# A change to a kernel

A Trainium2 kernel in raw Bass. Each change is traced through the code before it is run; then its result is given, and at the end why.

## The inputs

From the reference program:

~~~python
D_MODEL = 2048
BATCH = 1
SEQ = 256
DEPTH = 1
PLE_DIM = 256
N_HEADS = 16
HEAD_DIM = 128
D_ATTN = N_HEADS * HEAD_DIM
D_RNN = ((4 * D_MODEL // 3 + 255) // 256) * 256
N_RNN_BLOCKS = 16
RNN_BLOCK = D_RNN // N_RNN_BLOCKS
CONV_WIDTH = 4
LRU_C = 8.0
D_FF = ((8 * D_MODEL + 3 * 256 - 1) // (3 * 256)) * 256
Q_BLOCK = 128
EPS = 1e-6
IN_WIDTHS = (D_RNN, D_RNN, D_ATTN, D_ATTN, D_ATTN, D_MODEL, D_MODEL)
D_IN = sum(IN_WIDTHS)
IN_SPLIT_POINTS = tuple(int(v) for v in np.cumsum(IN_WIDTHS)[:-1])
DEPTH_2 = 2
D_MIX = D_MODEL
A_HEADS = 4
A_HEAD_DIM = 128
A_QK_HALF = A_HEAD_DIM // 2
D_A = A_HEADS * A_HEAD_DIM
B_HEADS = 8
B_HEAD_DIM = 128
D_B = B_HEADS * B_HEAD_DIM
DILATED_PATTERNS = ((128, 1), (512, 4), (2048, 16))
D_C = D_MIX - D_A - D_B
CONV_WIDTH_2 = 31
BLOCK = 128
N_BUCKETS = 32
MAX_DISTANCE = 2048
N_ATTN_HEADS = A_HEADS + B_HEADS
ALPHA = (2 * DEPTH_2) ** 0.25
BETA = (8 * DEPTH_2) ** -0.25
EPS_2 = 1e-5
D_IN_2 = sum(IN_SIZES)
def setup_inputs(seed=0):
    out = dict(first_inputs(seed))
    for name, value in second_inputs(seed + 1).items():
        if name != "x":
            out[name + "_2"] = value
    return out
def setup_inputs(seed=0):
    import zlib
    import numpy as np
    out = dict(_drawn_inputs(seed))
    spreads = {}
    factors = {'g_mix': 5.259,
     'b_rg_a': 8.0,
     'b_rg_x': 8.0,
     'q_gain': 8.0,
     'k_gain': 8.0,
     'g_ffn': 4.262,
     'g_ple': 27.907,
     'diff_lambda_2': 6.755,
     'diff_head_gain_2': 43.367,
     'conv_b_2': 8.0,
     'conv_ln_g_2': 41.856,
     'conv_ln_b_2': 38.124}
    for name, (base, spread) in spreads.items():
        noise = np.random.default_rng([zlib.crc32(name.encode()), seed]).standard_normal(out[name].shape)
        drawn = base * np.exp(spread * noise) if base else spread * noise
        out[name] = __import__('jax').numpy.asarray(drawn.astype(out[name].dtype))
    for name, factor in factors.items():
        out[name] = (out[name] * factor).astype(out[name].dtype)
    return out
~~~

## The kernel

This version passes the check below. Parts that the changes do not touch are left out, as marked.

~~~python
import numpy as np
from contextlib import ExitStack
from collections import namedtuple
import concourse.bass as bass
from concourse import mybir
STOP = None
P = 128
T = 256
NB = T // P
D = 2048
DC = D // P
RNN = 2816
# ... lines 13 to 19 left out
COLS = 256
SLOTS = 4
UK = 4
# ... lines 23 to 53 left out
    after = np.tril(np.ones((P, P), np.float32), -1)
    ones = np.ones((P, P), np.float32)
    before = np.triu(np.ones((P, P), np.float32), 1)
# ... lines 57 to 135 left out
def program(nc, A, turns, real):
# ... lines 137 to 142 left out
    with ctx:
        def sb(name, shape, dt=fp):
            return ctx.enter_context(nc.sbuf_tensor(name, shape, dt))
        RAW = sb("RAW", [P, SLOTS, UK, COLS])
# ... lines 147 to 160 left out
        MATS = sb("MATS", [P, 3 * P])
# ... lines 162 to 168 left out
        IDENT, AFTER, ONES = (MATS[:, P * i:P * i + P] for i in range(3))
# ... lines 170 to 193 left out
        V = AL[:, 20 * 2 * T:22 * 2 * T].rearrange("p (b n) -> p b n", b=NB)
# ... lines 195 to 197 left out
        H_V = F[:, 0:1024].rearrange("p (b n) -> p b n", b=NB)
# ... lines 199 to 227 left out
        STATS = F[:, 512:512 + 60].rearrange("p (b g n) -> p b g n", b=NB, n=6)
        MOM = F[:, 576:576 + 2 * NB].rearrange("p (b n) -> p b n", b=NB)
        IRM, IRR, IRT, NMR = (F[:, 584 + NB * q:584 + NB * q + NB] for q in range(4))
# ... lines 231 to 233 left out
        OUTV = MIXf.rearrange("p (b d) -> p b d", b=NB)
# ... lines 235 to 331 left out
                    ahead[0] = 1
        NAMES = ["raw0", "raw1", "raw2", "raw3",
                 "hi", "lo",
                 "unit",
                 "evac",
                 "op",
                 "x_in0", "x_in1", "x_in2", "x_in3", "mats", "g_in", "vecs", "lam", "keep", "p_in", "tab", "strip", "tb", "out",
                 "tp",
                 "gain",
                 "tpd",
                 "xr",
                 "turned_x", "kept_x",
                 "half",
                 "rows_in",
                 "moments",
                 "rooted", "normed", "normed_p",
                 "turned_n",
                 "sq",
                 "ss",
                 "act",
                 "dve",
                 "scores",
                 "later",
                 "rms", "rms_read",
                 "heads",
                 "turned_h", "kept_h",
                 "scores2", "turned", "heads2",
                 "copies",
                 "sum", "sumsq",
                 "final", "gained", "mixed", "final_a",
                 "chain",
                 "achain",
                 "ready",
                 "strip0", "strip1", "strip2", "strip3", "strip4", "strip5", "strip6", "strip7",
                 "gh",
                 "acc",
                 "glu",
                 "taps",
                 "conv",
                 "wiped",
                 "xc",
                 "bd",
                 "bdd",
                 ]
        Semaphores = namedtuple("Semaphores", NAMES)
        s = Semaphores(*(ctx.enter_context(nc.semaphore("s_" + name)) for name in NAMES))
        raw_sems = [s.raw0, s.raw1, s.raw2, s.raw3]
        x_sems = [s.x_in0, s.x_in1, s.x_in2, s.x_in3]
        strip_sems = [s.strip0, s.strip1, s.strip2, s.strip3, s.strip4, s.strip5, s.strip6, s.strip7]
        strips, users = gate_tiles()
        last_user = [max(j for j in range(RC) if i in users[j]) for i in range(RC)]
        block = ctx.enter_context(nc.Block())
        def pair(X, i):
            return X[:, 2 * i:2 * i + 2, :] if isinstance(i, int) else X[:, bass.ds(2 * i, 2), :]
        def quarters(ap):
            return ap.rearrange("p (a n) -> p a n", n=P)
        def hi2(X, i, base=0):
            if isinstance(i, int):
                return X[:, base + 2 * i:base + 2 * i + 2, 0:T]
            return X[:, bass.ds(2 * i + base, 2), 0:T]
        def lo2(X, i, base=0):
            if isinstance(i, int):
                return X[:, base + 2 * i:base + 2 * i + 2, T:2 * T]
            return X[:, bass.ds(2 * i + base, 2), T:2 * T]
        def load_vectors(pool):
            row = VEC_ROWS[0][1]
            for name, rows in VEC_ROWS[1:]:
                src = A[name].rearrange("a k (c p) -> (a k c) p", p=P) if len(A[name].shape) == 3 else \
                    A[name].rearrange("a (c p) -> (a c) p", p=P)
                at = 0
                while at < rows:
                    r = (row + at) % P
                    m = min(rows - at, P - r)
                    t = (row + at) // P
                    pool.dma_start(RT[r:r + m, P * t:P * t + P], src[at:at + m, :]).then_inc(s.vecs, 16)
                    at += m
                row += rows
            pool.dma_start(KEEP, A["c_keep"]).then_inc(s.keep, 16)
            pool.dma_start(Fv[:, NB * D:NB * D + 512],
                         A["diff_lambda_2"].rearrange("l a d -> (l a d)").partition_broadcast(P)).then_inc(s.lam, 16)
        @block.sync
        def _(sp):
            c = Counts(sp, "sp", turns, real)
            sp.dma_start(RT[0:DC, 0:P], A["g_mix"].rearrange("a (c p) -> (a c) p", p=P)).then_inc(s.g_in, 16)
            def load_x(h):
                part = slice(D // 4 * h, D // 4 * (h + 1))
                sp.dma_start(F[:, 0:NB * D].rearrange("p (b d) -> p b d", b=NB)[:, :, part],
                             A["x"][0].rearrange("(b p) d -> p b d", p=P)[:, :, part]).then_inc(x_sems[h], 16)
            def load(grp, i):
                col = grp.col + grp.step * i if grp.step else grp.col
                cols = slice(col, col + grp.cols) if isinstance(col, int) else bass.ds(col, grp.cols)
                for k, nk in grp.units():
                    u = c.n.get("unit", 0)
                    if c.n.get("unit", 0) < DC // UK:
                        load_x(u)
                    if u >= SLOTS:
                        sp.wait_ge(s.lo, c.value("unit", 1 - SLOTS))
                    raw = RAW[:, u % SLOTS, :, :].rearrange("p (a b) c -> p a (b c)", a=grp.uk)
                    sp.dma_start(raw[:, 0:nk, :], grp.W[:, k:k + nk, cols])\
                        .then_inc(raw_sems[u % SLOTS], 16)
                    c.add("unit")
            for ph in phases:
                def turn(i):
                    for grp in ph.body:
                        load(grp, i)
                if ph.n:
                    turn(0)
                    c.loop(1, ph.n, turn)
            def store(b, g):
                sp.dma_start(A["out"][0, P * b:P * b + P, 512 * g:512 * g + 512],
                             OUTV[:, b, 512 * g:512 * g + 512]).then_inc(s.out, 16)
            sp.wait_ge(s.final, 1)
            store(0, 3)
            sp.wait_ge(s.final_a, 1)
            store(0, 0)
            sp.wait_ge(s.final, 2)
            store(1, 0)
            sp.wait_ge(s.final, 3)
            store(1, 1)
            sp.wait_ge(s.final_a, 2)
            store(0, 1)
            sp.wait_ge(s.final, 4)
            store(1, 2)
            sp.wait_ge(s.final_a, 3)
            store(0, 2)
            sp.wait_ge(s.final, 5)
            store(1, 3)
            sp.wait_ge(s.out, 16 * 4 * NB)
        @block.gpsimd
        def _(pool):
            def low_part(u):
                slot = u % SLOTS
                pool.wait_ge(s.hi, u + 1)
                if u:
                    pool.wait_ge(s.lo, u)
                nc.gpsimd.tensor_tensor(WL[:, slot, :, :], RAW[:, slot, :, :], WH[:, slot, :, :].bitcast(fp),
                                        ALU.subtract).then_inc(s.lo, 1)
                pool.wait_ge(s.lo, u + 1)
            load_vectors(pool)
            n = 0
            for i, (j0, pieces) in enumerate(strips):
                if i == 0:
                    pool.wait_ge(s.evac, GATES_FROM)
                if i >= 8:
                    pool.wait_ge(s.bd, last_user[i - 8] + 1)
                nc.gpsimd.memset(BDS[:, i % 8, :, :], 0.0).then_inc(s.wiped, 1)
                pool.wait_ge(s.wiped, i + 1)
                for n, r0, r1 in pieces:
                    at = RB * n - P * j0
                    for m, w in enumerate((A["w_rg_a"], A["w_rg_x"])):
                        pool.dma_start(BDS[r0 - P * i:r1 - P * i, i % 8, m, at:at + RB],
                                       w[0, n, r0 - RB * n:r1 - RB * n, :]).then_inc(strip_sems[i % 8], 16)
            for n in range(RC // 2):
                pool.wait_ge(s.evac, GROUPS_BEFORE_G_R + n + 1)
                par = (GROUPS_BEFORE_G_R + n) % 2
                nc.gpsimd.tensor_tensor(pair(XC, n), pair(XC, n), G[:, par, :, :], ALU.mult).then_inc(s.gh, 1)
                pool.wait_ge(s.gh, n + 1)
            pool.wait_ge(s.tpd, TPD_STRIP)
            pool.dma_start(strip_dram, MIXf[0:HEADS2, 3500:3884]).then_inc(s.strip, 16)
            pool.wait_ge(s.strip, 16)
            for h in range(HEADS2):
                pool.dma_start(rows_dram[h], strip_dram[h].partition_broadcast(P)).then_inc(s.copies, 16)
                pool.wait_ge(s.copies, 16 * (h + 1))
                rows = rows_dram[h]
                toeplitz = bass.AP(tensor=rows.tensor, offset=rows.offset + P - 1, ap=[[383, P], [1, T]])
                pool.dma_start(AB[:, h, :], toeplitz).then_inc(s.tb, 16)
                pool.wait_ge(s.tb, 16 * (h + 1))
            for u in pool_units["ple"]:
                low_part(u)
            n = 0
            for l in range(2 if not STOP else 0):
                pool.wait_ge(s.glu, l + 1)
                for tap in range(TAPS2 - POOL_TAPS, TAPS2):
                    for h in range(2):
                        opening = tap == TAPS2 - POOL_TAPS
                        for ch in (2 * h, 2 * h + 1):
                            to = CB[:, ch, :] if opening else PT[ch % 2]
                            ins = nc.gpsimd.tensor_scalar(to, HC[:, ch, tap + 2:tap + 2 + T],
                                                          vec("conv_dw_2", (l * TAPS2 + tap) * CONVC + ch), None,
                                                          ALU.mult)
                        n += 1
                        ins.then_inc(s.taps, 1)
                        pool.wait_ge(s.taps, n)
                        if not opening:
                            for ch in (2 * h, 2 * h + 1):
                                ins = nc.gpsimd.tensor_tensor(CB[:, ch, :], CB[:, ch, :], PT[ch % 2], ALU.add)
                            n += 1
                            ins.then_inc(s.taps, 1)
                            pool.wait_ge(s.taps, n)
                for u in pool_units[f"diffb{l}"]:
                    low_part(u)
                if l == 0:
                    for b in range(NB):
                        pool.wait_ge(s.rooted, b + 1)
                        for g in (2, 3):
                            y = OUTV[:, b, 512 * g:512 * g + 512]
                            nc.gpsimd.tensor_scalar(y, y, MOM[:, b, 0:1], IRR[:, b:b + 1], ALU.subtract, ALU.mult)\
                                .then_inc(s.normed_p, 1)
                            pool.wait_ge(s.normed_p, 2 * b + g - 1)
        strip_due = []
        _c = [0] * 8
        for i, (j0, pieces) in enumerate(strips):
            _c[i % 8] += 32 * len(pieces)
            strip_due.append(_c[i % 8])
        @block.scalar
        def _(act):
            c = Counts(act, "act", turns, real)
            def done(ins):
                ins.then_inc(s.achain, 1)
                act.wait_ge(s.achain, c.next("achain"))
            def split(grp, some=slice(None)):
                for nk in grp.fills()[some]:
# ... lines 544 to 547 left out
                    nc.scalar.activation(WH[:, u % SLOTS, 0:nk, :], RAW[:, u % SLOTS, 0:nk, :], ACT.Copy)\
# ... lines 549 to 564 left out
            def heads_root():
                from_dve()
                for b in range(NB):
# ... lines 568 to 769 left out
            def first_squares(h):
                for n in (2 * h, 2 * h + 1):
                    act.wait_ge(x_sems[n], 16)
                for b in range(NB):
# ... lines 774 to 777 left out
            def first_inverse(last):
                done(last)
                for b in range(NB):
                    last = nc.scalar.activation(der(D_SS + b), der(D_SS + b), ACT.Identity, bias=der(D_R + b))
                done(last)
                done(nc.scalar.activation(der(D_R, NB), der(D_SS, NB), ACT.Ln, scale=1.0 / D, bias=EPS))
                nc.scalar.activation(der(D_MS, NB), der(D_SS, NB), ACT.Identity, scale=1.0 / D, bias=EPS)
                nc.scalar.activation(der(D_R, NB), der(D_R, NB), ACT.Exp, scale=-0.5).then_inc(s.act, 1)
# ... lines 786 to 790 left out
            def tables():
# ... lines 792 to 795 left out
                act.dma_start(RT[:, 3072:3584].rearrange("p (b d) -> p b d", b=NB),
# ... lines 797 to 982 left out
            def post_outb(i, j, l):
# ... lines 984 to 991 left out
                if l and j == 2:
                    for b in range(NB):
                        rows_root()
                    for n in range(3):
                        act.wait_ge(s.mixed, n + 1)
                        nc.scalar.activation(OUTV[:, 0, 512 * n:512 * n + 512], PX[:, n, :], ACT.Copy)\
                            .then_inc(s.final_a, 1)
            def rows_root():
                act.wait_ge(s.moments, c.next("moments"))
                b = (c.n["moments"] - 1) % NB
# ... lines 1002 to 1023 left out
            act.dma_start(MATS[:, :], A["c_mats"]).then_inc(s.mats, 16)
            act.wait_ge(s.mats, 16)
            nc.scalar.activation(YH[:, 21, 0:2 * P], MATS[:, P:3 * P], ACT.Copy)
# ... lines 1027 to 1107 left out
        def _(dve):
# ... lines 1109 to 1114 left out
            def split(grp, some=slice(None)):
                for n in range(len(grp.units()))[some]:
# ... lines 1117 to 1126 left out
                    V_.tensor_tensor(WL[:, u % SLOTS, 0:nk, :], RAW[:, u % SLOTS, 0:nk, :],
# ... lines 1128 to 1161 left out
            def heads_normed(grp):
                par = c.n.get("group", 0) % 2
                from_act()
                r = der(D_RED + 8, 8).rearrange("p (b h) -> p b h", b=NB)
                done(V_.tensor_tensor(r, r, der(D_R, NB).unsqueeze(2).broadcast_to([P, NB, 4]), ALU.mult))
# ... lines 1167 to 1175 left out
            def heads_values(grp):
                par = c.n.get("group", 0) % 2
                dve.wait_ge(s.unit, c.next("seen", grp.seen))
                for b in range(NB):
# ... lines 1180 to 1422 left out
            def first_diagonal():
                inverse_root(der(D_MS, NB), der(D_R, NB), der(D_SS, NB))
                V_.scalar_tensor_tensor(der(D_MS, NB), der(D_R, NB), 1.0 / P, der(D_R, NB), ALU.mult, ALU.mult)
                for b in range(NB):
                    ins = V_.tensor_scalar(Gf[:, 1, P * b:P * b + P], IDENT, der(D_R + b), None, ALU.mult)
# ... lines 1428 to 1720 left out
            def rows_sum(grp, b, g):
# ... lines 1722 to 1724 left out
                y = OUTV[:, b, at:at + grp.cols]
# ... lines 1726 to 1732 left out
            def rows_stats(grp, b, g):
                return V_.bn_stats(STATS[:, b, g, :], OUTV[:, b, grp.col:grp.col + grp.cols])
            def rows_done(grp, g):
                dve.wait_ge(s.unit, c.next("seen", grp.seen))
                dve.wait_ge(s.kept_x, c.next("kept_x", grp.cols // COLS))
                for b in range(NB):
                    ins = rows_sum(grp, b, g)
                rows_read(grp, ins)
                for b in range(NB):
# ... lines 1742 to 1754 left out
            def rows_out(b, n):
                cols = slice(512 * n, 512 * n + 512)
                y = OUTV[:, b, cols]
# ... lines 1758 to 1760 left out
            def rows_gained():
                dve.wait_ge(s.rows_in, 32)
                for n in range(3):
                    cols = slice(512 * n, 512 * n + 512)
                    ins = V_.tensor_tensor(GAINED[:, n, :], OUTV[:, 0, cols], LN_G[:, cols], ALU.mult)
                done(ins)
            def rows_diagonals():
                done(V_.scalar_tensor_tensor(NMR[:, 0:1], MOM[:, 0, 0:1], -1.0, IRR[:, 0:1], ALU.mult, ALU.mult))
                V_.tensor_scalar(BY_ROOT, IDENT, IRR[:, 0:1], None, ALU.mult)
                V_.tensor_scalar(BY_MEAN, IDENT, NMR[:, 0:1], None, ALU.mult).then_inc(s.gained, 1)
# ... lines 1771 to 1783 left out
            def rows_normed(b, n):
                y = OUTV[:, b, 512 * n:512 * n + 512]
# ... lines 1786 to 1834 left out
            def derive_rest():
# ... lines 1836 to 1841 left out
                lam = Fv[:, NB * D:NB * D + 512].rearrange("p (g two d) -> p g two d", two=2, d=64)
# ... lines 1843 to 1918 left out
        def _(pe):
# ... lines 1920 to 1949 left out
            def rows_group(grp, fresh=(), mid=None, halves=False):
# ... lines 1951 to 1954 left out
                for half in range(NB if halves else 1):
                    for n, (k0, nk) in enumerate(units):
# ... lines 1957 to 1962 left out
                        for kk in range(nk):
# ... lines 1964 to 1966 left out
                            for b in (half,) if halves else range(NB):
# ... lines 1968 to 1971 left out
                        if not halves or half == NB - 1:
# ... lines 1973 to 1980 left out
            def turn_x(q):
                for n in (q, q + 1):
                    if n >= 2:
                        pe.wait_ge(s.kept_x, c.next("kept_x"))
                    for e in range(2):
                        for b in range(NB):
                            at = T * e + P * b
                            last = nc.tensor.transpose(PX[:, n % 2, at:at + P],
                                                       XRES[:, 2 * n + e, P * b:P * b + P], IDENT)
# ... lines 1990 to 1996 left out
            def turn_heads():
# ... lines 1998 to 2001 left out
                for b in range(NB):
                    for h in range(4):
                        at = T * (h % 2) + P * b
                        last = nc.tensor.transpose(PX[:, 2 + h // 2, at:at + P],
                                                   H_N[:, 2 * b + h // 2, P * (h % 2):P * (h % 2) + P], IDENT)
# ... lines 2007 to 2037 left out
            def rows_of_inverse():
                ready()
                for b in range(NB):
                    last = mm(PX[:, 0, P * b:P * b + P], ONES, Gf[:, 1, P * b:P * b + P], start=True, stop=True)
                last.then_inc(s.ss, 1)
            def vectors():
                pe.wait_ge(s.vecs, 16 * VEC_DMAS)
                pe.wait_ge(s.xr, DC // 4)
                for t in range(VEC_TILES):
                    m = min(P, VEC_N - P * t)
                    last = nc.tensor.transpose(PX[:, 2 + t // 4, P * (t % 4):P * (t % 4) + m],
                                               RT[0:m, P * t:P * t + P], IDENT[0:m, 0:m])
# ... lines 2050 to 2080 left out
            def after_gu0(i, j):
                if not (isinstance(i, int) and i == 0):
                    return
                if j == 0:
                    sum_acc(s.ss)
                    pe.wait_ge(s.p_in, 16)
                    for k in range(2):
                        for b in range(NB):
                            at = T * k + P * b
                            last = nc.tensor.transpose(PX[:, 1, at:at + P],
                                                       RT[:, 3072 + T * b + P * k:3072 + T * b + P * k + P], IDENT)
# ... lines 2092 to 2109 left out
            def pt_soft(comps):
                ready()
                for h in range(2):
                    x = S4[:, comps * h, :]
                    for to, frm in ((0, 0), (P, P), (2 * P, 2 * P)):
                        last = nc.tensor.transpose(PX[:, h, to:to + P], x[:, frm:frm + P], IDENT)
# ... lines 2116 to 2158 left out
            def turn_normed(q, halves):
                for b in halves:
# ... lines 2161 to 2164 left out
                    for e in range(2):
                        at, frm = T * e + P * b, P * (2 * q + e)
                        last = nc.tensor.transpose(PX[:, q % 4, at:at + P], OUTV[:, b, frm:frm + P], IDENT)
                return last
            def turn_pairs(q):
                for n in (q, q + 1):
                    turn_normed(n, range(NB)).then_inc(s.turned_n, 1)
# ... lines 2172 to 2180 left out
            def after_outb1(i, j):
                if j == 2:
                    pe.wait_ge(s.gained, 1)
                    for n in range(3):
# ... lines 2185 to 2187 left out
                        mm(PX[:, n, :], IDENT, LN_B[:, cols], start=False, stop=True).then_inc(s.mixed, 1)
# ... lines 2189 to 2193 left out
            def first_transposes(q):
# ... lines 2195 to 2199 left out
                for e in range(2):
                    for b in range(NB):
                        at = T * e + P * b
                        src = D * b + P * (2 * q + e)
                        last = nc.tensor.transpose(PX[:, q % 4, at:at + P], Fv[:, src:src + P], IDENT)
                last.then_inc(s.tp, 1)
            def keep_warm(par, n):
                for _ in range(n):
                    nc.tensor.transpose(PG[:, 2 * par, 0:P], IDENT, IDENT)
# ... lines 2209 to 2212 left out
            pe.wait_ge(s.g_in, 16)
            nc.tensor.transpose(PG[:, 3, 0:DC], RT[0:DC, 0:P], IDENT[0:DC, 0:DC]).then_inc(s.gain, 1)
# ... lines 2215 to 2258 left out
    data = {name: np.ascontiguousarray(inputs[name]) for name in _INS}
# ... lines 2260 to 2271 left out
~~~

## The check

Each version is built for the chip and then run in the instruction-level simulator with its race detector on. The run must end, and the outputs must be finite and agree with the reference within bounds. A version can fail by a data race, a semaphore race, a deadlock, NaN or inf, wrong values, a read of memory that it has not written, or a refusal by the build. The simulator fills memory that was never written with NaN and refuses most reads of bytes that still belong to an earlier tile.

## Change 1, to the kernel above

~~~diff
--- before.py
+++ after.py
@@ -412,6 +412,7 @@
         @block.sync
         def _(sp):
             c = Counts(sp, "sp", turns, real)
+            sp.dma_start(IDENT[:, 0:P].bitcast(mybir.dt.uint16)[:, 0:128], RAW[:, 3, 0, 0:64].bitcast(mybir.dt.uint16), transpose=True).then_inc(s.g_in, 16)
             sp.dma_start(RT[0:DC, 0:P], A["g_mix"].rearrange("a (c p) -> (a c) p", p=P)).then_inc(s.g_in, 16)
             def load_x(h):
                 part = slice(D // 4 * h, D // 4 * (h + 1))
~~~

### Trace

1. There is one hunk, at the head of `@block.sync`, before the `g_mix` load. It adds a transposing DMA on SP. Destination: `IDENT[:, 0:P]` seen as uint16, columns 0:128. Source: `RAW[:, 3, 0, 0:64]` seen as uint16. It adds 16 to `s.g_in`. Buffers touched: MATS (through IDENT), RAW slot 3; semaphore `g_in`. No loop or constant changes.

2. Shapes and legality. `IDENT` is `MATS[:, 0:128]` in fp32; as uint16 that is [128, 256], and `[:, 0:128]` keeps [128, 128], which is bytes 0 to 255 of each partition's MATS row. The source is 64 fp32 = 128 uint16, so [128, 128]. The Trainium skill's DMA page asks for HWDGE, an SBUF destination, a 2-byte dtype and partitions in multiples of 16. SP is HWDGE, the destination is SBUF, 128 is a multiple of 16, and the element is 2 bytes. The page names bf16 and fp16 beside "2-byte", so a uint16 refusal is possible but not shown. No size overruns its tensor. A build refusal stays open only on that dtype point.

3. Who else writes those destination bytes? ACT: `act.dma_start(MATS[:, :], A["c_mats"]).then_inc(s.mats, 16)`, followed by `act.wait_ge(s.mats, 16)`. It covers all 384 columns, hence fp32 columns 0:64 as well. Is either DMA ordered after the other? The new SP DMA is preceded by no `sp.wait_ge`; the only SP line before it makes `Counts`. Its completion goes to `g_in`. The only printed wait on `g_in` is PE's `pe.wait_ge(s.g_in, 16)`, and the ACT load is printed with no wait on `g_in` in front of it. Lines 1002 to 1023, before the ACT load, are left out. Even a wait there for `g_in` at 16 would not settle the order, as step 5 shows. The two DMAs come from different queues and both write IDENT's first 64 columns, a write-write overlap that no printed line orders.

4. Does that overlap matter on readers too? PE reads IDENT in `nc.tensor.transpose(PG[:, 3, 0:DC], RT[0:DC, 0:P], IDENT[0:DC, 0:DC])`, rows and columns 0 to 15, inside the overwritten 64 columns. ACT waits for `mats` and reads only `MATS[:, P:3 * P]`, columns 128 to 383, which the new DMA does not touch. If the transpose lands last, the identity's left half becomes RAW bytes, and every later transpose through IDENT suffers. If it lands first, the constants replace it. The result depends on the schedule.

5. The semaphore. Before the change one DMA brings `g_in` to 16, and PE's wait at 16 means the `g_mix` rows are in RT. Now two DMAs bring it to 32. The first may complete alone and give 16; also, increments from up to 16 engines of each may mix to 16. PE could pass with `RT[0:DC, 0:P]` unwritten. The skill's DMA page warns that two in-flight DMAs sharing a semaphore can pass a wait before either has fully landed. Being on one SP queue does not order their completion. This is a second fault, a semaphore race on PE's wait.

6. The source. Who writes `RAW[:, 3, 0, 0:64]` before this read? RAW is filled by `sp.dma_start(raw[:, 0:nk, :], grp.W[:, k:k + nk, cols])` with `u % SLOTS`. Slots for u = 0, 1, 2, 3 are 0, 1, 2, 3, so slot 3 is first written at u = 3, later in SP's stream. The new DMA is SP's first, so it reads memory with its initial NaN fill. The bytes are moved as uint16, in which a NaN fill is merely an integer pattern; whether the simulator objects to a raw copy of them is not shown. This is a real third fault.

7. The same source bytes at u = 3. `if u >= SLOTS` is false for u = 3, so no wait precedes the load into slot 3. The skill's DMA page says DMAs through one queue are not ordered in their writes, though an earlier read on the same engine and queue is done when a later descriptor completes. The two DMAs may be split differently over engines. This pair adds a possible read-write overlap.

8. Remaining places: `load_x`, `store` and the `out` count of 128 are untouched. No cycle of waits arises, since `g_in` only gains increments.

9. Ranking. The unordered writes of MATS columns 0:64 by SP's transpose and ACT's constant load are met as both queues start. The `g_in` ambiguity is met at PE's wait, later. The read of unwritten RAW is equally early and is the main rival, weakened by its integer view. The forecast is failure by a data race on MATS, with an unwritten read next and the semaphore race after it.

Verdict before the run: it fails with a data race (chance of passing: 2 in 100).

### Result

The version read memory that it had not written, or went out of bounds.

~~~text
RuntimeError: Attempt to read data for sbuf tensor RAW (id: 6) accessed memory that's uninitialized
~~~

## Trying a fix

Step 6 found it: the message's RAW is the source `RAW[:, 3, 0, 0:64]`, read before the u = 3 load. The patch fills those bytes first and, for steps 3, 5 and 7, gives the transpose its own semaphore, awaited before the `MATS` load and SP's later loads.

~~~diff
--- before.py
+++ after.py
@@ -373,4 +373,5 @@
                  "bd",
                  "bdd",
+                 "early",
                  ]
         Semaphores = namedtuple("Semaphores", NAMES)
@@ -413,5 +414,8 @@
         def _(sp):
             c = Counts(sp, "sp", turns, real)
-            sp.dma_start(IDENT[:, 0:P].bitcast(mybir.dt.uint16)[:, 0:128], RAW[:, 3, 0, 0:64].bitcast(mybir.dt.uint16), transpose=True).then_inc(s.g_in, 16)
+            sp.dma_start(RAW[:, 3, 0, 0:64], A["c_mats"][:, 0:64]).then_inc(s.early, 16)
+            sp.wait_ge(s.early, 16)
+            sp.dma_start(IDENT[:, 0:P].bitcast(mybir.dt.uint16)[:, 0:128], RAW[:, 3, 0, 0:64].bitcast(mybir.dt.uint16), transpose=True).then_inc(s.early, 16)
+            sp.wait_ge(s.early, 32)
             sp.dma_start(RT[0:DC, 0:P], A["g_mix"].rearrange("a (c p) -> (a c) p", p=P)).then_inc(s.g_in, 16)
             def load_x(h):
@@ -1023,4 +1027,5 @@
                     rows_high(2 * n)
                     rows_high(2 * n + 1)
+            act.wait_ge(s.early, 32)
             act.dma_start(MATS[:, :], A["c_mats"]).then_inc(s.mats, 16)
             act.wait_ge(s.mats, 16)
~~~

The source is written and its load complete before the transpose starts. At 32 the transpose has landed, so ACT's load restores all of `IDENT`, and the load of slot 3 follows the read. `g_in` again counts only `g_mix`. The risks are a left-out reader of `IDENT` that does not wait for `mats`, the slice of `c_mats`, and the one extra semaphore. None looks likely, and no wait cycle is added in printed lines. Chance of passing: 86 in 100.

The patched version passed the check.

The run confirms that filling the source, with the added waits, passes the check; the patched version was not run on a chip. No run tested the `MATS` wait or the move off `g_in` alone. The patch cures the fault and keeps the transpose, but ACT's load then overwrites its result. ACT's `c_mats` load waits for the transpose, and so does the `g_mix` load, which needs no such order. That no line uses `IDENT` or slot 3 of RAW before these waits rests on left-out lines as well, and only the passing run speaks for them.

## Why change 1 failed

The check itself decides the case: this DMA's read of memory that nothing has written fails, in its uint16 view too. Before the change these bytes were protected because SP, the printed writer of RAW, fills a slot before `low_part` or a `split` converts it, and no printed line used slot 3 at the head of a stream.

On a chip (not run) stale bytes would go to the first 64 fp32 columns of IDENT. Whether they stay depends on the order against ACT's `c_mats` load, which no printed line fixes, so harm from this read is unsettled. The shared `g_in` is a separate hazard there.

The trace in hindsight. Step 6 found the cause but weakened it by supposing that a uint16 view of the NaN fill might escape objection. The stated check lists "a read of memory that it has not written" among the failures, and the message came although the view was uint16. Step 9 repeated the discount and ranked the MATS overlap first, calling the read "equally early". A race needs a second access from ACT's queue, whereas the bad read needs only SP's first instruction and fails on every schedule. That was readable from `c = Counts(sp, "sp", turns, real)` followed at once by the new line.

The patched version also closes the other faults named. ACT issues its `MATS` load after `act.wait_ge(s.early, 32)`, when the transpose has landed. `g_in` again has one printed increment, the `g_mix` load. SP's own wait at 32 puts the u = 3 load after the transpose's read. Whether the simulator would have reported the MATS race or the `g_in` fault in the failing version is not shown by any run.

To carry over. When a read is added, at the head of a queue or elsewhere, find a write of its source bytes that is ordered before it. If every write of them comes after the read, a DMA's read of SBUF bytes fails this check on every schedule and in any dtype view.
